# A change to a kernel

A Trainium2 kernel in Tile for eight cores. Each change is traced through the code before it is run; then its result is given, and at the end why.

## The inputs

From the reference program:

~~~python
D_MODEL = 1024
BATCH = 1
SEQ = 512
DEPTH = 1
N_HEADS = 8
HEAD_DIM = 64
ATTN_WIDTH = N_HEADS * HEAD_DIM
MOBA_BLOCK = 256
MOBA_TOPK = 3
Q_CHUNK = 128
SSM_GROUP = 16
SSM_GROUPS = 32
SSM_WIDTH = SSM_GROUP * SSM_GROUPS
SSM_STATE = 64
DT_MIN = 1e-3
DT_MAX = 1e-1
D_FF = 2816
EPS = 1e-6
IN_WIDTH = 3 * ATTN_WIDTH + SSM_WIDTH + 2 * D_MODEL
SPLIT_POINTS = (ATTN_WIDTH, 2 * ATTN_WIDTH, 3 * ATTN_WIDTH, 3 * ATTN_WIDTH + SSM_WIDTH,
                3 * ATTN_WIDTH + SSM_WIDTH + D_MODEL)
kernel_name = "hybrid_moba_s5_macaron"
_drawn_inputs = setup_float32
def setup_float32(seed: int = 0) -> dict:
    key = jax.random.key(0)
    ks = jax.random.split(key, 32)
    L = DEPTH
    f32 = jnp.float32
    def w(k, shape, fan_in):
        return jax.random.normal(k, shape, f32) * fan_in ** -0.5
    def gain(k, shape):
        return 1.0 + 0.02 * jax.random.normal(k, shape, f32)
    n = jnp.arange(SSM_STATE, dtype=f32)
    lam_re = -0.5 + 0.01 * jax.random.normal(ks[10], (L, SSM_GROUPS, SSM_STATE), f32)
    lam_im = math.pi * n + 0.01 * jax.random.normal(ks[11], (L, SSM_GROUPS, SSM_STATE), f32)
    log_dt = jax.random.uniform(ks[12], (L, SSM_GROUPS), f32, math.log(DT_MIN), math.log(DT_MAX))
    return {
        "x": jax.random.normal(ks[0], (BATCH, SEQ, D_MODEL), f32),
        "ffn1_norm": gain(ks[1], (L, D_MODEL)),
        "ffn1_w_gate": w(ks[2], (L, D_MODEL, D_FF), D_MODEL),
        "ffn1_w_up": w(ks[3], (L, D_MODEL, D_FF), D_MODEL),
        "ffn1_w_down": w(ks[4], (L, D_FF, D_MODEL), D_FF),
        "mix_norm": gain(ks[5], (L, D_MODEL)),
        "w_in": w(ks[6], (L, D_MODEL, IN_WIDTH), D_MODEL),
        "w_attn_up": w(ks[7], (L, ATTN_WIDTH, D_MODEL), ATTN_WIDTH),
        "ssm_lambda_re": lam_re,
        "ssm_lambda_im": lam_im,
        "ssm_log_dt": log_dt,
        "ssm_b_re": w(ks[13], (L, SSM_GROUPS, SSM_STATE, SSM_GROUP), 2 * SSM_GROUP),
        "ssm_b_im": w(ks[14], (L, SSM_GROUPS, SSM_STATE, SSM_GROUP), 2 * SSM_GROUP),
        "ssm_c_re": w(ks[15], (L, SSM_GROUPS, SSM_GROUP, SSM_STATE), 2 * SSM_STATE),
        "ssm_c_im": w(ks[16], (L, SSM_GROUPS, SSM_GROUP, SSM_STATE), 2 * SSM_STATE),
        "ssm_d": jax.random.normal(ks[17], (L, SSM_WIDTH), f32),
        "w_ssm_glu": w(ks[18], (L, SSM_WIDTH, 2 * D_MODEL), SSM_WIDTH),
        "w_out": w(ks[19], (L, D_MODEL, D_MODEL), D_MODEL),
        "ffn2_norm": gain(ks[20], (L, D_MODEL)),
        "ffn2_w_gate": w(ks[21], (L, D_MODEL, D_FF), D_MODEL),
        "ffn2_w_up": w(ks[22], (L, D_MODEL, D_FF), D_MODEL),
        "ffn2_w_down": w(ks[23], (L, D_FF, D_MODEL), D_FF),
        "final_norm": gain(ks[24], (D_MODEL,)),
    }
def setup_float32(seed=0):
    import zlib
    import numpy as np
    out = dict(_drawn_inputs(seed))
    spreads = {}
    factors = {'ffn1_norm': 6.06,
     'mix_norm': 8.0,
     'ssm_lambda_re': 64.0,
     'ssm_lambda_im': 42.76,
     'ssm_log_dt': 44.16,
     'ssm_b_re': 61.216,
     'ssm_b_im': 62.296,
     'ssm_c_re': 60.176,
     'ssm_c_im': 61.352,
     'ffn2_norm': 7.618,
     'final_norm': 8.142}
    for name, (base, spread) in spreads.items():
        noise = np.random.default_rng([zlib.crc32(name.encode()), seed]).standard_normal(out[name].shape)
        drawn = base * np.exp(spread * noise) if base else spread * noise
        out[name] = __import__('jax').numpy.asarray(drawn.astype(out[name].dtype))
    for name, factor in factors.items():
        out[name] = (out[name] * factor).astype(out[name].dtype)
    return out
def setup_inputs():
    return {k: jnp.asarray(v).astype(jnp.bfloat16) for k, v in setup_float32(0).items()}
~~~

## The kernel

This version passes the check below. Parts that the changes do not touch are left out, as marked.

~~~python
import math
import numpy as np
import ml_dtypes
import concourse.bass as bass
from concourse import mybir
from concourse.libnrt import CoreAddress, get_dma_mask_from_physical, logical_to_physical_core_id
ACT = mybir.ActivationFunctionType
ALU = mybir.AluOpType
AX = mybir.AxisListType
BF = mybir.dt.bfloat16
F32 = mybir.dt.float32
FH = mybir.dt.float16
XS = 1.0 / 16.0
AS = 1.0 / 32.0
GROUPS = [list(range(8))]
ALL8 = ("core_a", "core_b", "hbm")
EPS = 1e-6
FT = (128, 128, 96)
FO = (0, 128, 256)
PB = (0, 1, 6, 7)
def input_shard_spec():
    return {
# ... lines 23 to 37 left out
def kernel(tc, ins, outs):
# ... lines 39 to 59 left out
    with tc.tile_pool(name="wp", bufs=1) as wp, tc.tile_pool(name="sp", bufs=1) as sp, tc.tile_pool(
        name="wk", bufs=2
    ) as wk, tc.tile_pool(name="ps", bufs=1, space=bass.MemoryType.PSUM) as pp, tc.manual_schedule(
        engines={mybir.EngineType.PE, mybir.EngineType.DVE, mybir.EngineType.Activation, mybir.EngineType.SP}
    ):
        turn = [0, 0]
        def bank(n, shape, dtype=F32):
            return pp.tile(shape, dtype, name=f"bk{n}", tag=f"bk{n}")
        def psum(shape, dtype=F32):
            turn[0] += 1
            return bank((turn[0] - 1) % 6, shape, dtype)
        def psum2(shape, dtype=F32):
            turn[1] += 1
            return bank(6 + (turn[1] - 1) % 2, shape, dtype)
        I32 = mybir.dt.int32
        def rsqrt(o, v, shape, name):
            b = wk.tile(shape, I32, name=name + "b")
            yield nc.vector.tensor_scalar(b[:], v.bitcast(I32), 1, None, op0=ALU.logical_shift_right)
            yield nc.vector.tensor_scalar(o.bitcast(I32), b[:], -1.0, 1597463007.0, op0=ALU.mult, op1=ALU.add)
            a = wk.tile(shape, F32, name=name + "a")
            for _ in range(2):
                yield nc.vector.tensor_tensor(a[:], o, o, op=ALU.mult)
                yield nc.vector.scalar_tensor_tensor(a[:], a[:], -0.5, v, op0=ALU.mult, op1=ALU.mult)
                yield nc.vector.scalar_tensor_tensor(o, a[:], 1.5, o, op0=ALU.add, op1=ALU.mult)
        def interleave(*chains):
            live = [iter(c) for c in chains]
            while live:
                for c in list(live):
                    if next(c, live) is live:
                        live.remove(c)
        gn1_row = sp.tile([8, 128], BF, name="gn1_row")
        nc.scalar.dma_start(out=gn1_row[:], in_=ins["ffn1_norm"][0, :].rearrange("(k p) -> k p", p=128))
        zero = sp.tile([128, 512], BF, name="zero")
        nc.vector.memset(zero[:], 0.0)
        def keep_clock(n, ps_):
            for _ in range(n):
                nc.tensor.matmul(ps_[:], zero[:, 0:128], zero[:], start=True, stop=True)
        psz = psum([128, 512])
        keep_clock(5, psz)
        ident_t = sp.tile([128, 128], BF, name="ident_t")
# ... lines 100 to 105 left out
        xr = sp.tile([128, 4, 1024], BF, name="xr", tag="t0")
        wg1 = wp.tile([128, 8, 352], BF, name="wg1", tag="wgt")
        wu1 = wp.tile([128, 8, 352], BF, name="wu1", tag="wut")
# ... lines 109 to 117 left out
        cf = sp.tile([128, 329], F32, name="cf")
        nc.sync.dma_start(out=cf[:], in_=cf_d[:, :])
        cbf = sp.tile([128, 384], BF, name="cbf")
        nc.sync.dma_start(out=cbf[:], in_=cbf_d[:, :])
        xo = sp.tile([64, 1024], BF, name="xo")
        nc.sync.dma_start(out=xo[:], in_=ins["x"][0, bass.ds(pid * 64, 64), :])
        wd1 = wp.tile([128, 3, 1024], BF, name="wd1")
        nc.sync.dma_start(out=wd1[:, 0:2, :], in_=ins["ffn1_w_down"][0, 0:256, :].rearrange("(k p) d -> p k d", p=128))
        nc.sync.dma_start(out=wd1[0:96, 2, :], in_=ins["ffn1_w_down"][0, 256:352, :])
        lam = sp.tile([128, 2, 3], BF, name="lam")
# ... lines 128 to 138 left out
        gn_row = sp.tile([16, 128], BF, name="gn_row")
        for i, n in enumerate(("mix_norm", "ffn2_norm")):
            nc.sync.dma_start(out=gn_row[i * 8:(i + 1) * 8, :], in_=ins[n][0, :].rearrange("(k p) -> k p", p=128))
        warm = sp.tile([1, 8], F32, name="warm")
        nc.vector.memset(warm[:], 0.0)
        def act_table(func):
            nc.scalar.activation(out=warm[:], in_=warm[:], func=func)
        act_table(ACT.Exp)
        bld = sp.tile([128, 2, 2, 16], BF, name="bld")
        for i, n in enumerate(("ssm_b_re", "ssm_b_im")):
            nc.gpsimd.dma_start(out=bld[:, i, :, :], in_=ins[n][0].rearrange("(a b) p h -> (b p) a h", b=2))
        cld = sp.tile([32, 2, 128], BF, name="cld")
# ... lines 151 to 156 left out
        dld = sp.tile([128, 4], BF, name="dld")
# ... lines 158 to 160 left out
        wi = wp.tile([128, 8, 512], BF, name="wi")
# ... lines 162 to 168 left out
        qa = sp.tile([66, 512], FH, name="qa")
        ka = sp.tile([66, 512], FH, name="ka")
        nc.sync.dma_start(out=ka[64:66, :], in_=kb_d[bass.ds(pid, 1), 0:2, :].rearrange("o r s -> (o r) s"))
        nc.sync.dma_start(out=qa[64:66, :], in_=kb_d[0, 2:4, :])
        wau = wp.tile([128, 4, 1024], BF, name="wau")
        wgl = wp.tile([128, 4, 2048], BF, name="wgl")
        v4 = ins["w_attn_up"][0].rearrange("(r b p) f -> r b p f", b=4, p=16)
        for b in range(4):
            nc.sync.dma_start(out=wau[:, b, :], in_=v4[:, b])
        g4 = ins["w_ssm_glu"][0].rearrange("(r b p) f -> r b p f", b=4, p=16)
        nc.sync.dma_start(out=wgl[:, 0, :], in_=g4[:, 0])
        wo = wp.tile([128, 8, 1024], BF, name="wo")
        wg2 = wp.tile([128, 8, 352], BF, name="wg2", tag="wgt")
        wu2 = wp.tile([128, 8, 352], BF, name="wu2", tag="wut")
        wd2 = wp.tile([128, 3, 1024], BF, name="wd2")
        identh = sp.tile([128, 128], FH, name="identh")
        nc.vector.tensor_copy(identh[:], ident)
        e2 = sp.tile([128, 48], FH, name="e2")
        nc.gpsimd.memset(e2[:], 0.0)
        with nc.allow_low_precision(reason="ones and zeros"):
            nc.vector.tensor_reduce(
                out=e2[:, 16:32], in_=identh[:].rearrange("p (r i) -> p i r", i=16), axis=AX.X, op=ALU.add
            )
        esum = e2[:, 16:32]
        idxs = sp.tile([128, 128], BF, name="idxs")
        nc.vector.tensor_scalar(idxs[:], ident, XS, None, op0=ALU.mult)
        onesm = sp.tile([128, 128], BF, name="onesm")
        nc.vector.memset(onesm[:], 1.0 / 1024.0)
        selb = sp.tile([128, 4, 240], FH, name="selb")
        nc.gpsimd.memset(selb[:], 0.0)
        nc.gpsimd.affine_select(
            out=selb[64:128, :, 112:128], in_=selb[64:128, :, 112:128], compare_op=ALU.not_equal, fill=1.0,
            base=0, pattern=[[-16, 4], [-1, 16]], channel_multiplier=1,
        )
        sel2 = sp.tile([128, 8, 112], FH, name="sel2", tag="sel2")
# ... lines 204 to 208 left out
        pb = sp.tile([128, 2, 2, 240], FH, name="pb")
        nc.gpsimd.memset(pb[:], 0.0)
        gn = sp.tile([128, 24], F32, name="gn")
        g1x = sp.tile([128, 8], F32, name="g1x")
        ssx = sp.tile([128, 16], F32, name="ssx")
        rsx = sp.tile([128, 4], F32, name="rsx")
        hT = sp.tile([128, 8, 512], FH, name="hT", tag="t2")
        psgu = [psum([128, 512]) for _ in range(4)]
        pst = {}
        def xtrans(k):
            pst[k] = psum2([128, 512], BF)
            for t in range(4):
                nc.tensor.transpose(pst[k][:, t * 128:(t + 1) * 128], xr[:, t, k * 128:(k + 1) * 128], ident)
        def xsquares(q):
            for t in range(4):
                junk = wk.tile([128, 256], BF, name="junk")
                xv = xr[:, t, q * 256:(q + 1) * 256]
                acc = ssx[:, 4 * t + q:4 * t + q + 1]
                if t == 0 or (t == 1 and q < 3):
                    nc.scalar.activation(out=junk[:], in_=xv, func=ACT.Square, accum_out=acc)
                else:
                    nc.vector.scalar_tensor_tensor(junk[:], xv, 1.0, xv, op0=ALU.mult, op1=ALU.mult, accum_out=acc)
        def xquarter(q):
# ... lines 232 to 242 left out
            else:
                nc.scalar.activation(out=hT[:, k, :], in_=pst[k][:], func=ACT.Copy, scale=g1x[:, k:k + 1])
            k += 1
            nc.scalar.activation(out=hT[:, k, :], in_=pst[k][:], func=ACT.Copy, scale=g1x[:, k:k + 1])
            if q == 0:
                xsquares(q)
        def gu1(q, fs):
            for f in fs:
                for k in (2 * q, 2 * q + 1):
                    for i, w in enumerate((wg1, wu1)):
                        nc.tensor.matmul(
                            psgu[2 * f + i][0:FT[f], :], w[:, k, FO[f]:FO[f] + FT[f]], hT[:, k, :],
                            start=(k == 0), stop=(k == 7),
                        )
        lamf = sp.tile([128, 2, 3], F32, name="lamf")
        lr = lamf[:, :, 0]
        li = lamf[:, :, 1]
        dt = sp.tile([128, 2], F32, name="dt")
# ... lines 261 to 263 left out
        for q in range(1, 4):
            if q == 3:
                nc.vector.tensor_copy(lamf[:], lam[:])
                nc.scalar.activation(out=dt[:], in_=lamf[:, :, 2], func=ACT.Exp)
            xquarter(q)
            gu1(q - 1, (1,))
            gu1(q, (0,))
        msx = sp.tile([128, 4], F32, name="msx")
        def rms0():
            yield nc.vector.tensor_reduce(
                out=msx[:], in_=ssx[:].rearrange("p (t h) -> p t h", h=4), axis=AX.X, op=ALU.add
            )
            yield nc.vector.tensor_scalar(
                msx[:], msx[:], XS * XS / 1024.0, EPS * XS * XS, op0=ALU.mult, op1=ALU.add
            )
            yield from rsqrt(rsx[:], msx[:], [128, 4], "rx")
        lrdt = sp.tile([128, 2], F32, name="lrdt")
        th = sp.tile([128, 2], F32, name="th")
        MAGIC = 12582912.0
        C1 = 6.28125
        C2 = 2 * math.pi - C1
        PI = 3.1415925
        def reduce_angle(ang, shape, name):
            n = wk.tile(shape, F32, name=name + "n")
            yield nc.vector.tensor_scalar(n[:], ang, 1.0 / (2 * math.pi), MAGIC, op0=ALU.mult, op1=ALU.add)
            yield nc.vector.tensor_scalar(n[:], n[:], -MAGIC, None, op0=ALU.add)
            yield nc.vector.scalar_tensor_tensor(ang, n[:], -C1, ang, op0=ALU.mult, op1=ALU.add)
            yield nc.vector.scalar_tensor_tensor(ang, n[:], -C2, ang, op0=ALU.mult, op1=ALU.add)
        sines = []
        def sincos(ang, shape, sin_out, cos_out, name):
            m = wk.tile(shape, F32, name=name + "m")
            m2 = wk.tile(shape, F32, name=name + "m2")
            yield nc.vector.tensor_scalar(m[:], ang, math.pi / 2, -2 * math.pi, op0=ALU.is_gt, op1=ALU.mult)
            yield nc.vector.tensor_scalar(m2[:], ang, PI, -PI, op0=ALU.min, op1=ALU.max)
            yield nc.vector.scalar_tensor_tensor(m[:], ang, math.pi / 2, m[:], op0=ALU.add, op1=ALU.add)
            yield nc.vector.tensor_scalar(m[:], m[:], PI, -PI, op0=ALU.min, op1=ALU.max)
            sines.append((sin_out, m2))
            sines.append((cos_out, m))
        def emit_sines():
            while sines:
                o, m = sines.pop(0)
                nc.scalar.activation(out=o, in_=m[:], func=ACT.Sin)
        sh9 = [128, 2, 9]
        mg = sp.tile(sh9, F32, name="mg")
        ph = sp.tile(sh9, F32, name="ph")
        den = sp.tile([128, 2], F32, name="den")
        tq = sp.tile([128, 2], F32, name="tq")
        ar = sp.tile(sh9, F32, name="ar")
        ai = sp.tile(sh9, F32, name="ai")
        rs0 = sp.tile([128, 512], F32, name="rs0")
        sh64 = [128, 2, 64]
        an64 = sp.tile(sh64, F32, name="an64")
        cosT = sp.tile(sh64, F32, name="cosT")
        sinT = sp.tile(sh64, F32, name="sinT")
        jb = jramp.unsqueeze(1).to_broadcast(sh9)
        def poles():
            yield nc.vector.tensor_tensor(den[:], lr, lr, op=ALU.mult)
            yield nc.vector.tensor_tensor(tq[:], li, li, op=ALU.mult)
            yield nc.vector.tensor_tensor(den[:], den[:], tq[:], op=ALU.add)
            yield nc.vector.tensor_tensor(th[:], li, dt[:], op=ALU.mult)
            yield nc.vector.tensor_tensor(lrdt[:], lr, dt[:], op=ALU.mult)
# ... lines 325 to 331 left out
        def phases():
            yield nc.vector.tensor_tensor(
                an64[:], ph[:, :, 8:9].to_broadcast(sh64), cramp.unsqueeze(1).to_broadcast(sh64), op=ALU.mult
            )
            yield from reduce_angle(an64[:], sh64, "r64")
            yield from sincos(an64[:], sh64, sinT[:], cosT[:], "s64")
        interleave(rms0(), poles())
        emit_sines()
        rsh = sp.tile([128, 4], FH, name="rsh")
# ... lines 341 to 346 left out
        rst = sp.tile([128, 384], F32, name="rst")
        nc.scalar.copy(out=rs0[:], in_=psrb[:])
# ... lines 349 to 364 left out
        def tail_scales(rs):
            for h in range(2):
                r = slice(h * 64, h * 64 + 64)
                nc.gpsimd.tensor_copy(rst[r, 0:256], rs[r, h * 256:h * 256 + 256])
            for q in range(4):
                r = slice(q * 32, q * 32 + 32)
                nc.gpsimd.tensor_copy(rst[r, 256:384], rs[r, q * 128:q * 128 + 128])
        def tail_glu(pa, pb_, o):
            for p, c0, n, parts in ((pa, 0, 256, 2), (pb_, 256, 128, 4)):
                r = rst[:, c0:c0 + n]
                tg = wk.tile([128, 512], F32, name="tg")
                nc.vector.tensor_tensor(tg[:, 0:n], p[:, 0, :], r, op=ALU.mult)
                sg = wk.tile([128, 512], FH, name="sg")
                nc.scalar.activation(out=sg[:, 0:n], in_=tg[:, 0:n], func=ACT.Silu)
                tu = wk.tile([128, 512], FH, name="tu", tag="tu")
                nc.vector.scalar_tensor_tensor(tu[:, 0:n], p[:, 1, :], AS, r, op0=ALU.mult, op1=ALU.mult)
# ... lines 381 to 390 left out
        act1 = sp.tile([128, 3, 512], FH, name="act1")
        def glu(n, pg, pu, rs, o):
            tg = wk.tile([128, 512], F32, name="tg")
            nc.vector.tensor_tensor(tg[0:n, :], pg[0:n, :], rs[0:n, :], op=ALU.mult)
            sg = wk.tile([128, 512], FH, name="sg")
            nc.scalar.activation(out=sg[0:n, :], in_=tg[0:n, :], func=ACT.Silu)
            tu = wk.tile([128, 512], FH, name="tu", tag="tu")
            nc.vector.scalar_tensor_tensor(tu[0:n, :], pu[0:n, :], AS, rs[0:n, :], op0=ALU.mult, op1=ALU.mult)
            return lambda: nc.vector.tensor_tensor(o(0), o(sg), o(tu), op=ALU.mult)
        nc.gpsimd.tensor_tensor(ar[:], ar[:], mg[:], op=ALU.mult)
        nc.gpsimd.tensor_tensor(ai[:], ai[:], mg[:], op=ALU.mult)
        nr = sp.tile([128, 2], F32, name="nr")
        t3 = sp.tile([128, 2], F32, name="t3")
        fr = sp.tile([128, 2], F32, name="fr")
        fi = sp.tile([128, 2], F32, name="fi")
        nc.gpsimd.tensor_scalar(nr[:], ar[:, :, 1], -1.0, None, op0=ALU.add)
        nc.gpsimd.tensor_tensor(fr[:], nr[:], lr, op=ALU.mult)
        nc.gpsimd.tensor_tensor(tq[:], ai[:, :, 1], li, op=ALU.mult)
        nc.gpsimd.tensor_tensor(fi[:], ai[:, :, 1], lr, op=ALU.mult)
        nc.gpsimd.tensor_tensor(t3[:], nr[:], li, op=ALU.mult)
        nc.gpsimd.tensor_tensor(fr[:], fr[:], tq[:], op=ALU.add)
        nc.gpsimd.tensor_tensor(fi[:], fi[:], t3[:], op=ALU.subtract)
        nc.gpsimd.tensor_tensor(fr[:], fr[:], den[:], op=ALU.mult)
        nc.gpsimd.tensor_tensor(fi[:], fi[:], den[:], op=ALU.mult)
        def run(chain):
            interleave(chain)
        def cmul(V, o_r, o_i, xr_, xi_, yr_, yi_, shape, name, neg=None):
            a1 = sp.tile(shape, F32, name="cm1" + name, tag="cm1" + name)
            a2 = sp.tile(shape, F32, name="cm2" + name, tag="cm2" + name)
            yield V.tensor_tensor(a1[:], xr_, yr_, op=ALU.mult)
            yield V.tensor_tensor(a2[:], xi_, yi_, op=ALU.mult)
            yield V.tensor_tensor(o_r, a1[:], a2[:], op=ALU.subtract)
            a3 = sp.tile(shape, F32, name="cm3" + name, tag="cm3" + name)
            a4 = sp.tile(shape, F32, name="cm4" + name, tag="cm4" + name)
            yr_, yi_ = neg or (yr_, yi_)
            yield V.tensor_tensor(a3[:], xr_, yi_, op=ALU.mult)
            yield V.tensor_tensor(a4[:], xi_, yr_, op=ALU.mult)
            yield V.tensor_tensor(o_i, a3[:], a4[:], op=ALU.add)
        bb = sp.tile([128, 2, 2, 16], F32, name="bb")
        sh16 = [128, 2, 16]
# ... lines 431 to 443 left out
        nc.tensor.transpose(psg2[:], gn_row[:], ident[0:16, 0:16])
        nc.scalar.copy(out=gn[:, 8:24], in_=psg2[:])
        psc = psum([128, 2, 32], BF)
        for i in range(2):
            nc.tensor.transpose(psc[:, i, :], cld[:, i, :], ident[0:32, 0:32])
        cc_ = sp.tile([128, 2, 2, 16], F32, name="cc_")
        nc.scalar.copy(out=cc_[:].rearrange("p i a h -> p (i a h)"), in_=psc[:].rearrange("p i x -> p (i x)"))
        ccn = sp.tile([128, 2, 2, 16], F32, name="ccn")
        nc.scalar.mul(ccn[:], cc_[:], -1.0)
# ... lines 453 to 455 left out
        xoT = sp.tile([128, 8, 64], BF, name="xoT")
        nc.scalar.copy(out=xoT[:], in_=pso[:])
        dec = sp.tile([128, 2, 2, 64], F32, name="dec")
        for a in range(2):
            nc.vector.tensor_copy(dec[:, a], mg[:, a:a + 1, 8:9].to_broadcast([128, 2, 64]))
        nc.vector.memset(dec[:, :, :, 0:1], 0.0)
        ab = [sp.tile([128, 2, 8, 16], FH, name=f"ab{a}") for a in range(2)]
        ca = [sp.tile([128, 2, 9, 16], FH, name=f"ca{a}") for a in range(2)]
        s8 = [128, 8, 16]
        s9 = [128, 9, 16]
        def ab_chain(V, a):
            return cmul(
                V, ab[a][:, 0], ab[a][:, 1],
                ar[:, a, 0:8].unsqueeze(2).to_broadcast(s8), ai[:, a, 0:8].unsqueeze(2).to_broadcast(s8),
                bb[:, 0, a].unsqueeze(1).to_broadcast(s8), bb[:, 1, a].unsqueeze(1).to_broadcast(s8), s8, "ab",
            )
        def ca_chain(a):
            return cmul(
                nc.vector, ca[a][:, 0], ca[a][:, 1],
                ar[:, a, :].unsqueeze(2).to_broadcast(s9), ai[:, a, :].unsqueeze(2).to_broadcast(s9),
                cc_[:, 0, a].unsqueeze(1).to_broadcast(s9), cc_[:, 1, a].unsqueeze(1).to_broadcast(s9), s9, f"ca{a}",
                neg=(ccn[:, 0, a].unsqueeze(1).to_broadcast(s9), ccn[:, 1, a].unsqueeze(1).to_broadcast(s9)),
            )
# ... lines 479 to 481 left out
        ys1 = [sp.tile([128, 8, 128], FH, name=f"ys1_{i}", tag=f"ys{i}") for i in range(4)]
        yr1 = [sp.tile([128, 8, 128], FH, name=f"yr1_{i}", tag=f"yr{i}") for i in range(4)]
        x1s = sp.tile([128, 8, 64], FH, name="x1s")
        x1g = [sp.tile([128, 128], FH, name=f"x1g_{i}") for i in range(4)]
        x1T = sp.tile([128, 4, 8, 128], FH, name="x1T", tag="t1")
        rs1 = sp.tile([128, 64], FH, name="rs1")
        rsa = sp.tile([128, 8, 64], FH, name="rsa")
        for hf in range(2):
            psd = [(psum2 if hf == 1 and dl < 2 else psum)([128, 512]) for dl in range(4)]
            for fs in (((0, 1), (2,)), ((0, 1, 2),))[hf]:
                for dl in range(4):
                    d0 = (hf * 4 + dl) * 128
                    for f in fs:
                        nc.tensor.matmul(
                            psd[dl][:], wd1[0:FT[f], f, d0:d0 + 128], act1[0:FT[f], f, :], start=(f == 0), stop=(f == 2)
                        )
            for dl in range(4):
                o = ys1[hf * 2 + dl // 2][:, :, (dl % 2) * 64:(dl % 2 + 1) * 64]
                i_ = psd[dl][:].rearrange("p (s r) -> p s r", s=8)
                nc.scalar.copy(out=o, in_=i_)
            if hf == 1:
                emit_sines()
                act_table(ACT.Sqrt)
        dcol = sp.tile([128, 4], F32, name="dcol", tag="dcol")
        jdh = sp.tile([128, 128], FH, name="jdh")
        diagd = sp.tile([128, 4, 128], FH, name="diagd")
        nc.vector.tensor_copy(dcol[:], dld[:])
        nc.vector.tensor_copy(jdh[:], jd)
        def make_diagd(a):
            for g in (2 * a, 2 * a + 1):
                nc.vector.tensor_scalar(diagd[:, g, :], ident, dcol[:, g:g + 1], None, op0=ALU.mult)
        with tc.collective(replica_groups=GROUPS, shared_outs=[y[:] for y in yr1] + [x1T[:], rsa[:]], sems=9) as cc:
            for pc in range(4):
# ... lines 515 to 518 left out
            win = sp.tile([128, 2, 2, 128], FH, name="win", tag="win")
            tsb = sp.tile([128, 4, 128], FH, name="tsb")
            def win_mats():
                psw = bank(7, [128, 4, 128], FH)
                for a in range(2):
                    for i in range(2):
                        nc.tensor.transpose(psw[:, a * 2 + i, :], ab[a][:, i].rearrange("p j h -> p (j h)"), identh[:])
                return lambda: nc.scalar.copy(
                    out=win[:].rearrange("p a i x -> p (a i x)"), in_=psw[:].rearrange("p y x -> p (y x)")
                )
            pstt = {}
            def t_mats(a, banks):
                for b in range(2):
                    g = 2 * a + b
                    pstt[g] = bank(banks[b], [128, 128])
                    nc.tensor.matmul(pstt[g][:], diagd[:, g, :], jdh[:], start=True, stop=False, skip_group_check=True)
                for l in range(8):
                    w0 = 112 - 16 * (7 - l)
                    for i in range(2):
                        for b in range(2):
                            nc.tensor.matmul(
                                pstt[2 * a + b][:, l * 16:128], pb[b * 64:(b + 1) * 64, a, i, w0:w0 + 128],
                                ca[a][b * 64:(b + 1) * 64, i, 0:8 - l, :].rearrange("p j h -> p (j h)"),
                                start=False, stop=(l == 7 and i == 1), skip_group_check=True,
                            )
            def t_evac(a, copy):
                for b in range(2):
                    copy(out=tsb[:, 2 * a + b, :], in_=pstt[2 * a + b][:])
            pss = bank(6, [128, 64])
            sqs = []
            def sqmm(ps_, pc):
                for dl in range(2):
                    nc.tensor.matmul(
                        ps_[:], onesm[:], sqs[pc][:, dl * 64:(dl + 1) * 64], start=(pc == 0 and dl == 0), stop=(pc == 3 and dl == 1)
                    )
            x1v = {}
            def x1sum(pc):
                psx = psxs[pc // 2][:, pc % 2, :]
                for h in range(2):
                    for j in range(4):
                        nc.tensor.matmul(
                            psx[j * 32:(j + 1) * 32, :], e2[:, 16 - 16 * h:48 - 16 * h], yr1[pc][:, 2 * j + h, :],
                            start=False, stop=(h == 1), skip_group_check=True,
                        )
                p3 = psx.rearrange("p (k r) -> p k r", k=2)
                nc.vector.tensor_tensor(
                    x1g[pc][:].rearrange("p (k r) -> p k r", k=2), p3,
                    gn[:, 8 + pc * 2:10 + pc * 2].unsqueeze(2).to_broadcast([128, 2, 64]), op=ALU.mult,
                )
                sq = sp.tile([128, 128], BF, name=f"sq{pc}")
                nc.scalar.activation(out=sq[:], in_=psx, func=ACT.Square)
                sqs.append(sq)
                return lambda: nc.scalar.copy(out=x1s[:, pc * 2:pc * 2 + 2, :], in_=p3)
            psxs = [bank(4 + i, [128, 2, 128]) for i in range(2)]
            for i in range(2):
                nc.tensor.matmul(
                    psxs[i][:].rearrange("p a x -> p (a x)"), idxs[:], xoT[:, i * 4:i * 4 + 4, :].rearrange("p k r -> p (k r)"),
                    start=True, stop=False, skip_group_check=True,
                )
            keeps = [x1sum(0), x1sum(1), x1sum(2)]
            make_diagd(0)
            t_mats(0, (2, 3))
            win_evac = win_mats()
            keeps.append(x1sum(3))
            win_evac()
            t_evac(0, nc.vector.tensor_copy)
            for pc in range(4):
                inc = cc.remote_dma_broadcast_einops(
                    x1T[:, pc], x1g[pc][:], remote_sem=cc.sems[4 + pc], repeat="R p f -> S p R f"
                )
                cc.wait_inc(cc.sems[4 + pc], inc, acquire=[x1T[:, pc]])
            psp = {}
            def proj(pc, qs, dls=(0, 1)):
                for q in qs:
                    c = (1, 0, 2, 3)[q]
                    if pc == 0:
                        psp[q] = bank(PB[q], [128, 512])
                    for dl in dls:
                        k = pc * 2 + dl
                        nc.tensor.matmul(
                            psp[q][:], wi[:, k, c * 128:(c + 1) * 128], x1T[:, pc, :, dl * 64:(dl + 1) * 64],
                            start=(k == 0), stop=(k == 7),
                        )
            proj(0, (0,))
            for pc in range(4):
                sqmm(pss, pc)
            epst = sp.tile([128, 1], F32, name="epst")
            nc.gpsimd.memset(epst[:], EPS * XS * XS)
            ss1 = sp.tile([128, 64], F32, name="ss1")
            nc.scalar.activation(out=ss1[:], in_=pss[:], func=ACT.Sqrt, bias=epst[:])
            with nc.allow_low_precision(reason="a scale of float16 operands"):
                nc.vector.reciprocal(rs1[:], ss1[:])
            act_table(ACT.Gelu_apprx_tanh)
            for q in keeps:
                q()
            make_diagd(1)
            ca1 = ca_chain(1)
            for _ in range(4):
                next(ca1)
# ... lines 618 to 624 left out
        gate = sp.tile([1, 224], F32, name="gate")
# ... lines 626 to 632 left out
        vu = sp.tile([128, 512], FH, name="vu")
# ... lines 634 to 637 left out
        gts = [sp.tile([128, 512], FH, name=f"gts{i}") for i in range(2)]
        gtm = [wk.tile([128, 512], FH, name="tu", tag="tu") for _ in range(2)]
# ... lines 640 to 648 left out
        vsb = sp.tile([128, 4, 64], FH, name="vsb")
        for a in range(2):
            nc.scalar.copy(out=vsb[:, 2 * a:2 * a + 2, :], in_=psV[a][:])
        cats = sp.tile([128, 512], FH, name="cats")
        cata = sp.tile([64, 512], FH, name="cata")
# ... lines 654 to 659 left out
        SB = ((1, 0), (1, 128), (0, 0), (5, 0))
        def scores(t):
            kk = (t + 1) * 128
            if t == 0:
                bk = sb
            else:
                bk = bank(SB[t][0], [128, 512])
            psS[t] = bk[:, SB[t][1]:SB[t][1] + kk]
            nc.tensor.matmul(psS[t], qa[:, t * 128:(t + 1) * 128], ka[:, 0:kk], start=True, stop=False)
            nc.tensor.matmul(psS[t][:, kk - 128:kk], ident, mask, start=False, stop=True)
            return bk
        def rowmax(t, eng=nc.vector):
            kk = (t + 1) * 128
            nm[t] = sp.tile([128, 1], F32, name=f"nm{t}")
            nc.vector.tensor_reduce(out=nm[t][:], in_=psS[t], axis=AX.X, op=ALU.max, negate=True)
        def expo(t):
            kk = (t + 1) * 128
            pt[t] = sp.tile([128, 512], FH, name=f"pt{t}")
            rsum[t] = sp.tile([128, 1], F32, name=f"rsum{t}")
            nc.scalar.activation(out=pt[t][:, 0:kk], in_=psS[t], func=ACT.Exp, bias=nm[t][:], accum_out=rsum[t][:])
        def diag(t, eng=nc.vector):
            dg[t] = sp.tile([128, 128], FH, name=f"dg{t}")
            nc.vector.reciprocal(rsum[t][:], rsum[t][:])
            eng.tensor_scalar(dg[t][:], ident, rsum[t][:], None, op0=ALU.mult)
        ptt = {}
        def ptrans(t, bk, c0=0):
            ptt[t] = bk[:, c0:c0 + (t + 1) * 128]
            for j in range(t + 1):
                nc.tensor.matmul(
                    ptt[t][:, j * 128:(j + 1) * 128], pt[t][:, j * 128:(j + 1) * 128], dg[t][:], start=True, stop=True
                )
        def pevac(t, copy):
            pts[t] = sp.tile([128, 512], FH, name=f"pts{t}")
            copy(out=pts[t][:, 0:(t + 1) * 128], in_=ptt[t])
        def pv(t):
            for j in range(t + 1):
                nc.tensor.matmul(
                    pso2[t // 2][:, t % 2 * 128:(t % 2 + 1) * 128], vs[:, j, :], pts[t][:, j * 128:(j + 1) * 128], start=(j == 0), stop=(j == t)
                )
        gto = sp.tile([128, 2, 8, 64], FH, name="gto")
        cato = sp.tile([128, 2, 4, 64], FH, name="cato")
        def up(ps_, w_, off, i, ms):
            for m in ms:
                for b in range(4):
                    nc.tensor.matmul(
                        ps_[:, m - ms[0], :], w_[:, b, off + m * 128:off + (m + 1) * 128], cato[:, i, b, :],
                        start=(b == 0), stop=(b == 3),
                    )
        sh4 = [128, 2, 2, 64]
        z1 = sp.tile(sh4, FH, name="z1")
        z2 = sp.tile(sh4, FH, name="z2")
        zz = sp.tile(sh4, FH, name="zz")
        gg = sp.tile(sh4, FH, name="gg")
        st = sp.tile(sh4, FH, name="st")
# ... lines 714 to 718 left out
        for g in range(4):
            a, b = g // 2, g % 2
            for i in range(2):
                nc.tensor.matmul(
                    psX[b * 64:(b + 1) * 64, a, i, :], win[:, a, i, b * 64:(b + 1) * 64], vsb[:, g, :], start=True, stop=True
                )
        nc.vector.tensor_tensor(z1[:], psX[:], cosb, op=ALU.mult)
        nc.vector.tensor_tensor(z2[:], psX[:], sinb, op=ALU.mult)
        nc.vector.tensor_tensor(zz[:, :, 0], z1[:, :, 0], z2[:, :, 1], op=ALU.add)
        nc.vector.tensor_tensor(zz[:, :, 1], z1[:, :, 1], z2[:, :, 0], op=ALU.subtract)
        nc.vector.tensor_tensor_scan(
            gg[:].rearrange(fl), dec[:].rearrange(fl), zz[:].rearrange(fl), 0.0, op0=ALU.mult, op1=ALU.add
        )
        nc.vector.tensor_tensor(z1[:], gg[:], cosb, op=ALU.mult)
        nc.vector.tensor_tensor(z2[:], gg[:], sinb, op=ALU.mult)
        nc.vector.tensor_tensor(st[:, :, 0], z1[:, :, 0], z2[:, :, 1], op=ALU.subtract)
        nc.vector.tensor_tensor(st[:, :, 1], z1[:, :, 1], z2[:, :, 0], op=ALU.add)
        t_mats(1, (2, 3))
        t_evac(1, nc.scalar.copy)
        scores(3)
        scores(2)
        sb = scores(1)
        scores(0)
        psY = [bank((4, 6)[i], [128, 2, 64]) for i in range(2)]
        for g in range(4):
            nc.tensor.matmul(
                psY[g % 2][:, g // 2, :], tsb[:, g, :], vsb[:, g, :], start=(g < 2), stop=False, skip_group_check=True
            )
        psv = bank(2, [128, 4, 64], FH)
        for j in range(4):
            nc.tensor.transpose(psv[:, j, :], vu[0:64, j * 128:(j + 1) * 128], identh[0:64, 0:64])
        vs = sp.tile([128, 4, 64], FH, name="vs")
        nc.scalar.copy(out=vs[:], in_=psv[:])
        proj(1, (3,))
        for a in range(2):
            for i in range(2):
                for b in range(2):
                    nc.tensor.matmul(
                        psY[b][:, a, 1:64], ca[a][b * 64:(b + 1) * 64, i, 1:9, :].rearrange("p j h -> p (j h)"),
                        st[b * 64:(b + 1) * 64, a, i, 0:63], start=False, stop=(i == 1), skip_group_check=True,
                    )
        for t in (3, 2, 1, 0):
            rowmax(t)
        yg = sp.tile([128, 4, 64], FH, name="yg")
        for b in range(2):
            nc.scalar.activation(out=yg[:, b:4:2, :], in_=psY[b][:], func=ACT.Gelu_apprx_tanh)
        act_table(ACT.Exp)
        proj(2, (3,))
# ... lines 767 to 775 left out
        proj(3, (3,))
        with tc.collective(replica_groups=GROUPS, shared_outs=[gto[:], cato[:]], sems=4) as cc:
            def gate_out(i):
                inc = cc.remote_dma_broadcast_einops(
                    gto[:, i], gts[i][:], remote_sem=cc.sems[i], rearrange="R p (S f) -> S p R f", sizes={"S": 8}
                )
                cc.wait_inc(cc.sems[i], inc, acquire=[gto[:, i]])
            def cat_out(i):
                inc = cc.remote_dma_broadcast_einops(
                    cato[:, i], cats[64:128, :] if i else cata[:], remote_sem=cc.sems[2 + i],
                    rearrange="R (b p) (S f) -> S (R p) b f", sizes={"S": 8, "b": 4},
                )
                cc.wait_inc(cc.sems[2 + i], inc, acquire=[cato[:, i]])
# ... lines 789 to 806 left out
            proj(3, (2,), (1,))
            pevac(3, nc.scalar.copy)
            pevac(2, nc.scalar.copy)
            pevac(1, nc.vector.tensor_copy)
            pevac(0, nc.vector.tensor_copy)
            nc.scalar.activation(out=gts[1][:], in_=gtm[1][:], func=ACT.Tanh, scale=0.5)
            gate_out(1)
            pso2 = [bank(i, [64, 256]) for i in (5, 0)]
            for t in (1, 0, 3, 2):
                pv(t)
            nc.vector.tensor_copy(cata[:, 0:256], pso2[0][:])
            nc.scalar.copy(out=cata[:, 256:512], in_=pso2[1][:])
            cat_out(0)
            nc.vector.tensor_tensor(gtm[0][:], psp[2][:], rsaf, op=ALU.mult)
            nc.scalar.activation(out=gts[0][:], in_=gtm[0][:], func=ACT.Tanh, scale=0.5)
            gate_out(0)
        def step(n, src):
            nc.sync.dma_start(out=gate[0:1, 32 * n:32 * n + 32], in_=src.bitcast(F32))
        g2v = ins["ffn2_w_gate"][0].rearrange("(k p) f -> p k f", p=128)
        u2v = ins["ffn2_w_up"][0].rearrange("(k p) f -> p k f", p=128)
        def load2(h):
            nc.sync.dma_start(out=wg2[:, h * 2:h * 2 + 2, :], in_=g2v[:, h * 2:h * 2 + 2, :])
            nc.sync.dma_start(out=wu2[:, h * 2:h * 2 + 2, :], in_=u2v[:, h * 2:h * 2 + 2, :])
# ... lines 830 to 839 left out
        tG = sp.tile([128, 8, 64], FH, name="tG")
        m1 = sp.tile([128, 8, 64], FH, name="m1")
        m2 = sp.tile([128, 8, 64], FH, name="m2")
        mg2 = sp.tile([128, 8, 64], FH, name="mg2")
        psW = [bank(i, [128, 2, 64]) for i in (1, 3, 6, 2)]
        ident32 = sp.tile([128, 128], FH, name="ident32", tag="win")
        nc.gpsimd.tensor_scalar(ident32[:], identh[:], 2.0 / XS, None, op0=ALU.mult)
        def wout(pc, ks):
            for k in ks:
                for m in range(2):
                    nc.tensor.matmul(
                        psW[pc][:, m, :], wo[:, k, (pc * 2 + m) * 128:(pc * 2 + m + 1) * 128], mg2[:, k, :],
                        start=False, stop=(k == 7), skip_group_check=True,
                    )
        halves = [(h, slice(h * 4, h * 4 + 4), range(h * 4, h * 4 + 4)) for h in range(2)]
        for h, hs, ms in halves:
            up(psG[h], wgl, 1024, 1, ms)
            nc.scalar.activation(out=tG[:, hs], in_=psG[h][:], func=ACT.Tanh, scale=0.5)
        nc.vector.tensor_scalar(m2[:], gto[:, 1], 0.5, 0.5, op0=ALU.mult, op1=ALU.add)
        for h, hs, ms in halves:
            nc.vector.scalar_tensor_tensor(tG[:, hs], tG[:, hs], 1.0, m2[:, hs], op0=ALU.add, op1=ALU.mult)
        for h, hs, ms in halves:
            up(psVv[h], wgl, 0, 1, ms)
            up(psA[h], wau, 0, 0, ms)
            nc.vector.tensor_tensor(tG[:, hs], tG[:, hs], psVv[h][:], op=ALU.mult)
            nc.vector.scalar_tensor_tensor(m1[:, hs], gto[:, 0, hs], 1.0, psA[h][:], op0=ALU.add, op1=ALU.mult)
            nc.vector.tensor_tensor(mg2[:, hs], m1[:, hs], tG[:, hs], op=ALU.add)
        act_table(ACT.Sqrt)
        tsum = sp.tile([128, 4, 64], FH, name="tsum", tag="sel2")
        nc.gpsimd.memset(tsum[:], 0.0)
        for j in range(4):
            nc.gpsimd.tensor_copy(tsum[:, j, j::4], esum)
        def w_resid(pc):
            nc.tensor.matmul(
                psW[pc][:].rearrange("p k r -> p (k r)"), ident32[:], x1s[:, pc * 2:pc * 2 + 2, :].rearrange("p k r -> p (k r)"),
                start=True, stop=False, skip_group_check=True,
            )
        for pc in range(3):
            w_resid(pc)
        for pc in range(4):
# ... lines 880 to 882 left out
        x2s = sp.tile([128, 8, 64], FH, name="x2s")
        x2g = [sp.tile([128, 128], FH, name=f"x2g_{i}") for i in range(4)]
        x2T = sp.tile([128, 4, 8, 128], FH, name="x2T", tag="t2")
        rs2 = sp.tile([128, 64], F32, name="rs2")
        gns = sp.tile([128, 8], F32, name="gns")
        nc.gpsimd.tensor_scalar(gns[:], gn[:, 16:24], XS * 0.5, None, op0=ALU.mult)
        rsb = sp.tile([128, 8, 64], F32, name="rsb")
        pss2 = bank(7, [128, 64])
        sqs = []
        for pc in range(4):
            wout(pc, range(4, 8))
# ... lines 894 to 898 left out
            sq = sp.tile([128, 128], BF, name=f"sqb{pc}")
            nc.scalar.activation(out=sq[:].rearrange("p (k r) -> p k r", k=2), in_=psW[pc][:], func=ACT.Square, scale=XS * 0.5)
            sqs.append(sq)
        psR = bank(5, [64, 8, 128], FH)
        rrow = sp.tile([64, 1024], FH, name="rrow")
        resid = sp.tile([128, 2, 256], FH, name="resid")
        psz2 = bank(0, [128, 512])
        keep_clock(1, psz2)
        for k in range(4):
            nc.tensor.transpose(psR[:, k, :], x2s[:, k, :], identh[:])
        for k in range(4, 8):
            nc.tensor.transpose(psR[:, k, :], x2s[:, k, :], identh[:])
        with tc.collective(replica_groups=GROUPS, shared_outs=[x2T[:], rsb[:]], sems=5) as cc:
            for pc in range(4):
# ... lines 913 to 917 left out
            def gu2(f, ks):
                for k in ks:
                    for i, w in enumerate((wg2, wu2)):
                        nc.tensor.matmul(
                            psgu[2 * f + i][0:FT[f], :], w[:, k, FO[f]:FO[f] + FT[f]],
                            x2T[:, k // 2, :, (k % 2) * 64:(k % 2 + 1) * 64], start=(k == 0), stop=(k == 7),
                        )
            gu2(0, (0, 1))
            for pc in range(4):
                sqmm(pss2, pc)
            ss2 = sp.tile([128, 64], F32, name="ss2")
            nc.scalar.activation(out=ss2[:], in_=pss2[:], func=ACT.Sqrt, bias=epst[:])
            nc.vector.reciprocal(rs2[:], ss2[:])
            act_table(ACT.Silu)
            inc = cc.remote_dma_broadcast_einops(rsb[:], rs2[:], remote_sem=cc.sems[4], repeat="R p f -> S p R f")
            cc.wait_inc(cc.sems[4], inc, acquire=[rsb[:]])
        nc.sync.dma_start(out=gate[0:1, 160:224], in_=x2T[0:1, 1, 7, :].bitcast(F32))
        load2(3)
        nc.sync.dma_start(out=wd2[:, 0:2, :], in_=ins["ffn2_w_down"][0, 0:256, :].rearrange("(k p) d -> p k d", p=128))
        nc.sync.dma_start(out=wd2[0:96, 2, :], in_=ins["ffn2_w_down"][0, 256:352, :])
        rsbf = rsb[:].rearrange("p s r -> p (s r)")
        fina = sp.tile([128, 2, 8, 256], BF, name="fina", tag="t1")
# ... lines 940 to 950 left out
        act2 = sp.tile([128, 3, 512], FH, name="act2")
# ... lines 952 to 966 left out
        gfin = sp.tile([128, 256], BF, name="gfin")
        for j in range(4):
            nc.sync.dma_start(out=gfin[j::4, :], in_=ins["final_norm"][j * 256:(j + 1) * 256].partition_broadcast(32))
        ys2 = [sp.tile([128, 1024], FH, name=f"ys2_{i}", tag=f"ys{i}") for i in range(4)]
        yr2 = sp.tile([128, 4, 1024], FH, name="yr2", tag="t0")
        fin = sp.tile([128, 2, 256], BF, name="fin")
        def half(tile, t):
            return tile[(t % 2) * 64:(t % 2) * 64 + 64, t // 2]
        def down(t, fs, psd):
            for f in fs:
                for dh in range(2):
                    nc.tensor.matmul(
                        psd[dh][:], act2[0:FT[f], f, t * 128:(t + 1) * 128], wd2[0:FT[f], f, dh * 512:(dh + 1) * 512],
                        start=(f == 0), stop=(f == 2),
                    )
        def evac(t, psd):
            nc.vector.tensor_copy(ys2[t][:, 0:512], psd[0][:])
            nc.scalar.copy(out=ys2[t][:, 512:1024], in_=psd[1][:])
        act_table(ACT.Sqrt)
        DB = ((3, 6), (0, 1), (2, 4), (5, 7))
        psd = {t: [bank(n, [128, 512]) for n in DB[t]] for t in range(2)}
# ... lines 988 to 992 left out
        for t in range(2, 4):
            psd[t] = [bank(n, [128, 512]) for n in DB[t]]
            down(t, (0, 1, 2), psd[t])
            evac(t, psd[t])
        with tc.collective(replica_groups=GROUPS, shared_outs=[yr2[:]], sems=4) as cc:
            for t in range(4):
                inc = cc.remote_dma_broadcast_einops(
# ... lines 1000 to 1002 left out
        ssf = sp.tile([128, 4], F32, name="ssf")
        nc.gpsimd.memset(ssf[:], 0.0)
        msf = sp.tile([128, 4], F32, name="msf")
        rsf = sp.tile([128, 4], F32, name="rsf")
        bss = [slice((t % 2) * 64, (t % 2) * 64 + 64) for t in range(4)]
        psf = [bank(n, [128, 256]) for n in (3, 6, 0, 1)]
        def fin_own(t):
            nc.tensor.matmul(psf[t][bss[t], :], identh[:, bss[t]], resid[:, t // 2, :], start=True, stop=False)
        def fin_add(t):
            for j in range(4):
                nc.tensor.matmul(
                    psf[t][bss[t], :], tsum[:, j, :], yr2[:, t, j * 256:(j + 1) * 256], start=False, stop=(j == 3)
                )
        def fin_square(t):
            bs = bss[t]
            sqf = wk.tile([128, 256], BF, name="sqf")
            nc.scalar.activation(out=sqf[bs, :], in_=psf[t][bs, :], func=ACT.Square, accum_out=ssf[bs, t:t + 1])
        def fin_norm(t):
            bs = bss[t]
            psn = bank((2, 4, 5, 7)[t], [128, 1])
            nc.tensor.matmul(psn[bs, :], pairm[:, bs], ssf[:, t:t + 1], start=True, stop=True)
            nc.scalar.activation(out=msf[bs, t:t + 1], in_=psn[bs, :], func=ACT.Sqrt, bias=epst[bs, :])
            nc.vector.reciprocal(rsf[bs, t:t + 1], msf[bs, t:t + 1])
            nc.vector.scalar_tensor_tensor(
                half(fin, t), psf[t][bs, :], rsf[bs, t:t + 1], gfin[bs, :], op0=ALU.mult, op1=ALU.mult
            )
# ... lines 1029 to 1042 left out
        fin_norm(3)
        with tc.collective(replica_groups=GROUPS, shared_outs=[fina[:]], sems=4) as cc:
            for arm in tc.SwitchCoreId([mybir.EngineType.Pool]):
                rank = arm.logical % 8
# ... lines 1047 to 1061 left out
~~~

## The check

Each version is built for the chip and then run in the instruction-level simulator with its race detector on. The run must end, and the outputs must be finite and agree with the reference within bounds. A version can fail by a data race, a semaphore race, a deadlock, NaN or inf, wrong values, a read of memory that it has not written, or a refusal by the build. The simulator fills memory that was never written with NaN and refuses most reads of bytes that still belong to an earlier tile. Tile gives a tile its slot at its first write; tiles of one tag take their slots in the order in which the code first writes them, while other ready work may be reordered; a deadlock over slots is found when the kernel is built.

## Change 1, to the kernel above

~~~diff
--- before.py
+++ after.py
@@ -183,13 +183,6 @@
         wd2 = wp.tile([128, 3, 1024], BF, name="wd2")
         identh = sp.tile([128, 128], FH, name="identh")
         nc.vector.tensor_copy(identh[:], ident)
-        e2 = sp.tile([128, 48], FH, name="e2")
-        nc.gpsimd.memset(e2[:], 0.0)
-        with nc.allow_low_precision(reason="ones and zeros"):
-            nc.vector.tensor_reduce(
-                out=e2[:, 16:32], in_=identh[:].rearrange("p (r i) -> p i r", i=16), axis=AX.X, op=ALU.add
-            )
-        esum = e2[:, 16:32]
         idxs = sp.tile([128, 128], BF, name="idxs")
         nc.vector.tensor_scalar(idxs[:], ident, XS, None, op0=ALU.mult)
         onesm = sp.tile([128, 128], BF, name="onesm")
@@ -502,6 +495,13 @@
             if hf == 1:
                 emit_sines()
                 act_table(ACT.Sqrt)
+        e2 = sp.tile([128, 48], FH, name="e2")
+        nc.vector.memset(e2[:], 0.0)
+        with nc.allow_low_precision(reason="ones and zeros"):
+            nc.vector.tensor_reduce(
+                out=e2[:, 16:32], in_=identh[:].rearrange("p (r i) -> p i r", i=16), axis=AX.X, op=ALU.add
+            )
+        esum = e2[:, 16:32]
         dcol = sp.tile([128, 4], F32, name="dcol", tag="dcol")
         jdh = sp.tile([128, 128], FH, name="jdh")
         diagd = sp.tile([128, 4, 128], FH, name="diagd")
@@ -530,8 +530,8 @@
             def t_mats(a, banks):
                 for b in range(2):
                     g = 2 * a + b
-                    pstt[g] = bank(banks[b], [128, 128])
-                    nc.tensor.matmul(pstt[g][:], diagd[:, g, :], jdh[:], start=True, stop=False, skip_group_check=True)
+                    pstt[g] = banks[b]
+                    nc.tensor.matmul(pstt[g], diagd[:, g, :], jdh[:], start=(a == 1 or b == 0), stop=False, skip_group_check=True)
                 for l in range(8):
                     w0 = 112 - 16 * (7 - l)
                     for i in range(2):
@@ -543,17 +543,18 @@
                             )
             def t_evac(a, copy):
                 for b in range(2):
-                    copy(out=tsb[:, 2 * a + b, :], in_=pstt[2 * a + b][:])
-            pss = bank(6, [128, 64])
+                    copy(out=tsb[:, 2 * a + b, :], in_=pstt[2 * a + b])
+            tb = bank(2, [128, 3, 128])
+            pss = tb[:, 2, 0:64]
             sqs = []
             def sqmm(ps_, pc):
                 for dl in range(2):
                     nc.tensor.matmul(
-                        ps_[:], onesm[:], sqs[pc][:, dl * 64:(dl + 1) * 64], start=(pc == 0 and dl == 0), stop=(pc == 3 and dl == 1)
+                        ps_, onesm[:], sqs[pc][:, dl * 64:(dl + 1) * 64], start=(pc == 0 and dl == 0), stop=(pc == 3 and dl == 1)
                     )
             x1v = {}
             def x1sum(pc):
-                psx = psxs[pc // 2][:, pc % 2, :]
+                psx = psxs[pc][:]
                 for h in range(2):
                     for j in range(4):
                         nc.tensor.matmul(
@@ -569,19 +570,19 @@
                 nc.scalar.activation(out=sq[:], in_=psx, func=ACT.Square)
                 sqs.append(sq)
                 return lambda: nc.scalar.copy(out=x1s[:, pc * 2:pc * 2 + 2, :], in_=p3)
-            psxs = [bank(4 + i, [128, 2, 128]) for i in range(2)]
-            for i in range(2):
+            psxs = [bank(n, [128, 128]) for n in (4, 5, 3, 6)]
+            for pc in range(4):
                 nc.tensor.matmul(
-                    psxs[i][:].rearrange("p a x -> p (a x)"), idxs[:], xoT[:, i * 4:i * 4 + 4, :].rearrange("p k r -> p (k r)"),
+                    psxs[pc][:], idxs[:], xoT[:, pc * 2:pc * 2 + 2, :].rearrange("p k r -> p (k r)"),
                     start=True, stop=False, skip_group_check=True,
                 )
             keeps = [x1sum(0), x1sum(1), x1sum(2)]
             make_diagd(0)
-            t_mats(0, (2, 3))
+            t_mats(0, (tb[:, 0], tb[:, 1]))
+            t_evac(0, nc.vector.tensor_copy)
             win_evac = win_mats()
             keeps.append(x1sum(3))
             win_evac()
-            t_evac(0, nc.vector.tensor_copy)
             for pc in range(4):
                 inc = cc.remote_dma_broadcast_einops(
                     x1T[:, pc], x1g[pc][:], remote_sem=cc.sems[4 + pc], repeat="R p f -> S p R f"
@@ -605,7 +606,7 @@
             epst = sp.tile([128, 1], F32, name="epst")
             nc.gpsimd.memset(epst[:], EPS * XS * XS)
             ss1 = sp.tile([128, 64], F32, name="ss1")
-            nc.scalar.activation(out=ss1[:], in_=pss[:], func=ACT.Sqrt, bias=epst[:])
+            nc.scalar.activation(out=ss1[:], in_=pss, func=ACT.Sqrt, bias=epst[:])
             with nc.allow_low_precision(reason="a scale of float16 operands"):
                 nc.vector.reciprocal(rs1[:], ss1[:])
             act_table(ACT.Gelu_apprx_tanh)
@@ -733,7 +734,7 @@
         nc.vector.tensor_tensor(z2[:], gg[:], sinb, op=ALU.mult)
         nc.vector.tensor_tensor(st[:, :, 0], z1[:, :, 0], z2[:, :, 1], op=ALU.subtract)
         nc.vector.tensor_tensor(st[:, :, 1], z1[:, :, 1], z2[:, :, 0], op=ALU.add)
-        t_mats(1, (2, 3))
+        t_mats(1, [bank(n, [128, 128])[:] for n in (2, 3)])
         t_evac(1, nc.scalar.copy)
         scores(3)
         scores(2)
@@ -924,7 +925,7 @@
                         )
             gu2(0, (0, 1))
             for pc in range(4):
-                sqmm(pss2, pc)
+                sqmm(pss2[:], pc)
             ss2 = sp.tile([128, 64], F32, name="ss2")
             nc.scalar.activation(out=ss2[:], in_=pss2[:], func=ACT.Sqrt, bias=epst[:])
             nc.vector.reciprocal(rs2[:], ss2[:])
~~~

### Trace

1. The hunks in order.
 - Removal of `e2`, its GpSimd memset, the reduce and `esum` from the setup section.
 - The same lines return after the first down projection, with `nc.vector.memset(e2[:], 0.0)`. SBUF `e2` is [128, 48] FH.
 - `t_mats` takes APs in place of bank numbers, and its first matmul gets `start=(a == 1 or b == 0)`.
 - `t_evac` reads the AP. `tb = bank(2, [128, 3, 128])` holds two T matrices and `pss = tb[:, 2, 0:64]`. `sqmm` uses `ps_` without `[:]`.
 - `psxs` becomes four tiles on banks 4, 5, 3, 6 with four opening matmuls; `x1sum` indexes `psxs[pc]`.
 - `t_mats(0, ...)` writes `tb[:, 0]` and `tb[:, 1]`; `t_evac(0)` moves ahead of `win_mats`.
 - The Sqrt reads `pss`; `t_mats(1, ...)` gets banks 2 and 3; the second `sqmm` call passes `pss2[:]`.

2. Does `e2` still have its bytes before every read? The memset and the reduce are now both on VectorE, the memset first; Tile tracks the overlapping write to columns 16..31 and adds the wait. `identh` is written in setup. The printed readers are `x1sum` (`e2[:, 16 - 16 * h:48 - 16 * h]`, columns 16..47 for h=0 and 0..31 for h=1) and the `tsum` copies of `esum`, both later in program order. Lines 204 to 208, which build `sel2`, are left out, so whether they name `esum` is not visible and nothing is assumed. The reduce stays inside `allow_low_precision`. In the printed lines the move closes.

3. Bank sizes and legality. `tb` is 3 x 128 x 4 = 1536 bytes per partition, within one 2048-byte bank. `tb[:, 0]` is bytes 0..511, `tb[:, 1]` 512..1023, `pss` 1024..1279. Each `psxs` tile is 512 bytes. The operands are PSUM outputs of matmuls, and VectorE or ScalarE reads of fp32, which those engines may do. `psxs[pc][:]` is [128, 128], matching two `xoT` slabs of 64 columns.

4. `psxs`: does each group start correctly? For pc=0..3 the opener `idxs` x `xoT[:, 2pc:2pc+2]` runs with `start=True` over all four quadrants of its own bank. Then `x1sum(pc)` adds with `start=False`: for h=0, j=0..3 write partitions 0..31, 32..63, 64..95, 96..127, and h=1 repeats them. The stationary operand `e2` has all 128 rows, so these are column tiles over the full row range, at different partitions. The bits set by the opener make each write add. The indices 0, 1, 2, 3 match the four tiles, so this closes.

5. Can the new bank order hold a slot for ever? `psxs[2]` sits on bank 3 and `psxs[3]` on bank 6. Their last printed readers are the `keeps` copies, run by `for q in keeps: q()`, before `t_mats(1)` asks for bank 3. `proj(0, (0,))` asks only for PB[0] = 0. `psp[2]` wants PB[2] = 6, and the printed early call does not include q=2; the calls in the left-out lines follow the `keeps` loop. `tb` ends with the Sqrt read of `pss`, ahead of `t_mats(1)`'s bank 2. `win_mats` takes bank 7. No cycle shows.

6. `has_written` in `tb`. For a=0, b=0 the `diagd` matmul has `start=True`: it clears the bits of the whole bank over all quadrants and sets columns 0..127. For b=1, `start=False` meets clear bits in columns 128..255, so it overwrites and sets them. This is the Trainium skill's (PSUM page) working idiom of one `first_mm` for two groups on disjoint columns. Later matmuls without `start` add. The arithmetic of the seed is right.

7. `sqmm(pss, 0)` with dl=0 has `start=True` and clears the bits of bank 2 again. Does that spoil T? All T matmuls precede it on TensorE, and bits are cleared, not data. `t_evac(0)` reads `tb[:, 0]` and `tb[:, 1]` on VectorE while `sqmm` writes `tb[:, 2]` on TensorE, but Tile orders same-bank accesses of two engines within a tensor. The remaining seven `sqmm` matmuls add to the 64 columns set by the first. Closed.

8. Who writes the bank inside the l loop, and from which array rows? The lines are `pstt[2 * a + b][:, l * 16:128], pb[b * 64:(b + 1) * 64, a, i, w0:w0 + 128], ca[a][b * 64:(b + 1) * 64, i, 0:8 - l, :]`. Contraction is 64 rows:
 - b=0 takes partitions 0..63, row groups 0 and 1;
 - b=1 takes partitions 64..127, row groups 2 and 3.
 The stationary operand has 128 columns, so each output covers all four quadrants.

 First trip, l=0, i=0: w0 = 112 - 112 = 0. b=0 writes 128 columns at bytes 0..511 of bank 2, then b=1 writes 128 columns at bytes 512..1023 of bank 2. Middle trip, l=4: w0 = 64, 64 columns each, bytes 256..511 and 768..1023. Last trip, l=7: w0 = 112, 16 columns each, bytes 448..511 and 960..1023. With i=0, 1 there are 32 matmuls, alternating between the two row tiles.

9. Does anything order those neighbours? They are two instructions of one engine with no semaphore between them, and their outputs do not overlap in bytes, so there is no data dependency either. TensorE queue order remains. The Trainium skill's PSUM page states that different row tiles cannot access one PSUM bank at the same time, that software must ensure this, and that two such writes into one bank x quadrant raise the collision error from 4 fp32 columns up. Here the width is 16 to 128 columns. Its TensorE page states that matmuls on distinct row groups run concurrently, starts about 4 ns apart, so in-order starts and ends do not keep them apart. Tile gives two TensorE instructions queue order only and leaves exactly this case to the author, whom the Tile page tells to give each row tile its own PSUM tile.

10. Does the old form show the same conflict? It used `t_mats(0, (2, 3))`, b=0 in bank 2 and b=1 in bank 3, so the row tiles never met in a bank. The new `t_mats(1, ...)` still has separate banks 2 and 3. `psY[b]` also separates its two row halves by banks 4 and 6. The two `diagd` matmuls use all 128 rows and overlap both row groups, so only the l loop is exposed, and only for a=0.

11. Weighing. Seed flags, sizes, bank lifetimes and the moved `e2` hold in the printed lines. The fault met first is in `t_mats(0, (tb[:, 0], tb[:, 1]))`: the first b=0, b=1 pair of the l loop puts two row tiles into bank 2, all quadrants, with no wait between them, and this repeats on every l and i. It does not depend on how other work is scheduled. The forecast is a PSUM bank conflict reported as a data race.

Verdict before the run: it fails with a data race (chance of passing: 6 in 100).

### Result

The version failed with a data race.

~~~text
concourse.bass_interp.WorkerRaceCondition: Worker process crashed during simulation: 2 (exit code 1), 3 (exit code 1), 4 (exit code 1), 5 (exit code 1), 7 (exit code 1), 8 (exit code 1)
Worker 2 raised bass_rust.PsumBankConflict: PSUM bank conflict (core 1): PE WRITE(bk2_721) and the earlier PE WRITE(bk2_721) both use PSUM bank 2, partitions 0-31, and nothing orders them: the earlier instruction is PE instruction #478 and engine PE is only synchronized with PE instructions through #472. PSUM collision: two Tensor Engine matmuls from different row tiles (stationary operands at SBUF partitions 0 and 64, tiling mode 64x128) write the same PSUM bank quadrant (partitions 0-127 and 0-127) without ordering. The PE array runs different row tiles of one tiling mode concurrently; on tr [cut]
Prior Instruction I-767 :  PE Matmult out=[dt.float32@bk2_721_set:[[384, 128], [1, 128]]] in=[dt.float16@ca0_597_set:[[288, 64], [1, 128]], dt.float16@pb_215_set:[[960, 64], [1, 128]]] start_tensor_calc=False stop_tensor_calc=False tile_size=(64, 128) tile_position=(0, 0) ldweights=False  layer=timed_kernel
Current Instruction I-768 :  PE Matmult out=[dt.float32@bk2_721_set+128:[[384, 128], [1, 128]]] in=[dt.float16@ca0_597_set+18432:[[288, 64], [1, 128]], dt.float16@pb_215_set+61440:[[960, 64], [1, 128]]] start_tensor_calc=False stop_tensor_calc=False tile_size=(64, 128) tile_position=(64, 0) ldweights=False  layer=timed_kernel
Prior Instruction Traceback:
File "kernel.py", line 581, in kernel
t_mats(0, (tb[:, 0], tb[:, 1]))
File "kernel.py", line 539, in t_mats
nc.tensor.matmul(
~~~

## Trying a fix

Steps 8 and 9 found it: I-767 and I-768, row tiles at partitions 0 and 64 in mode 64x128, write `bk2_721` in bank 2 unordered. The message is cut after "on tr". The repair must give b=1 its own bank; bank 1 has no printed live tile there.

~~~diff
--- before.py
+++ after.py
@@ -532,5 +532,5 @@
                     g = 2 * a + b
                     pstt[g] = banks[b]
-                    nc.tensor.matmul(pstt[g], diagd[:, g, :], jdh[:], start=(a == 1 or b == 0), stop=False, skip_group_check=True)
+                    nc.tensor.matmul(pstt[g], diagd[:, g, :], jdh[:], start=True, stop=False, skip_group_check=True)
                 for l in range(8):
                     w0 = 112 - 16 * (7 - l)
@@ -545,6 +545,7 @@
                 for b in range(2):
                     copy(out=tsb[:, 2 * a + b, :], in_=pstt[2 * a + b])
-            tb = bank(2, [128, 3, 128])
-            pss = tb[:, 2, 0:64]
+            tb = bank(2, [128, 2, 128])
+            tb1 = bank(1, [128, 128])
+            pss = tb[:, 1, 0:64]
             sqs = []
             def sqmm(ps_, pc):
@@ -579,5 +580,5 @@
             keeps = [x1sum(0), x1sum(1), x1sum(2)]
             make_diagd(0)
-            t_mats(0, (tb[:, 0], tb[:, 1]))
+            t_mats(0, (tb[:, 0], tb1[:]))
             t_evac(0, nc.vector.tensor_copy)
             win_evac = win_mats()
~~~

Row tile 0 now writes only bank 2 and row tile 64 only bank 1, so the neighbours never meet, and each group opens its own bank. `tb` takes 1024 bytes and still holds `pss`. The new risk is bank 1: the printed down projection is evacuated before, and `proj` for q=1 likely comes later, but left-out lines could hold it. `sqmm` clears bank 2 only after `t_evac(0)`. A pass is likely. Chance of passing: 86 in 100.

The patched version passed the check.

The run confirms that nothing unordered is left in this check, and that the left-out lines leave bank 1 usable there, at which the try guessed; the patched version was not run on a chip. The patch cures the fault: each row tile has its own bank. The try's "must" is too strict, since the rule forbids only unordered writes: a wait between the two row tiles' writes would also meet it. It gives up packing both T matrices into bank 2, so bank 1 is used as well. `pss` still shares bank 2 with one T matrix.

## Why change 1 failed

The deciding rule is on the Trainium skill's PSUM page: different row tiles may not access one PSUM bank at the same time, and software must order them. TensorE queue order does not do that. Before the change, `t_mats(0, (2, 3))` gave b=0 and b=1 a bank each.

A run on a chip would be harmed too: that page measured error 1004 at 4 or more fp32 columns per matmul, and these have 16 to 128.

The trace in hindsight. The forecast was right, by the right cause. Steps 8 and 9 decided it, and step 10 rightly names the protection in the earlier kernel.

Steps 2 and 5 rested partly on left-out lines (the `sel2` section, the other `proj` calls). The patched version keeps the moved `e2` and the four-bank `psxs`, so its pass settles those doubts for the simulator. It opens both groups with `start=True`, so `start=False` for b=1, closed in step 6, is not run to its end.

To carry over. When a change lets several matmuls write one PSUM bank, check the start partitions and heights of their SBUF operands: disjoint columns and correct start flags do not protect writes from two row tiles of one tiling mode to the same quadrant of that bank when nothing orders them.
